# A change to a kernel

A Trainium2 kernel in Tile. Each change is traced through the code before it is run; then its result is given, and at the end why.

## The inputs

From the reference program:

~~~python
D_MODEL = 1024
BATCH = 1
SEQ = 1024
DEPTH = 1
D_MIX = D_MODEL
D_SGU = D_MIX // 2
SGU_GROUPS = 4
SGU_GROUP_DIM = D_SGU // SGU_GROUPS
CHUNK = 128
N_HEADS = 8
HEAD_DIM = (D_MIX - D_SGU) // N_HEADS
N_KV_HEADS = 2
GQA_GROUP = N_HEADS // N_KV_HEADS
ROT_DIM = HEAD_DIM // 4
ROPE_THETA = 500000.0
IDX_HEADS = 8
IDX_DIM = 64
TOPK_MAX = 256
Q_BLOCK = 128
D_FF = 4 * D_MODEL
EPS = 1e-6
COL_SIZES = (D_SGU, D_SGU,
             N_HEADS * HEAD_DIM,
             N_KV_HEADS * HEAD_DIM,
             N_KV_HEADS * HEAD_DIM,
             IDX_HEADS * IDX_DIM,
             IDX_DIM,
             IDX_HEADS)
D_IN = sum(COL_SIZES)
kernel_name = "hybrid_sgu_dsa_block"
_first_inputs = setup_inputs
_narrow_inputs = setup_inputs
~~~

The reference program's inputs, by name, type and shape:

~~~text
x: float32 [1, 1024, 1024]
c: float32 [1, 1024]
positions: int32 [1, 1024]
w_ada: float32 [1, 1024, 6144]
b_ada: float32 [1, 6144]
g_pre_mix: float32 [1, 1024]
w_in: float32 [1, 1024, 2376]
g_sgu_v: float32 [1, 512]
w_spatial: float32 [1, 4, 128, 128]
b_spatial: float32 [1, 4, 128]
g_out_sgu: float32 [1, 512]
g_out_attn: float32 [1, 512]
w_out: float32 [1, 1024, 1024]
g_post_mix: float32 [1, 1024]
g_pre_ffn: float32 [1, 1024]
w_ff1: float32 [1, 1024, 4096]
w_ff2: float32 [1, 4096, 1024]
g_post_ffn: float32 [1, 1024]
~~~

## The kernel

This version passes the check below. Parts that the changes do not touch are left out, as marked.

~~~python
import math
from contextlib import ExitStack
import concourse.bass as bass
import concourse.tile as tile
from concourse import mybir
from concourse._compat import with_exitstack
from concourse.masks import make_identity
F32 = mybir.dt.float32
F32R = mybir.dt.float32r
BF = mybir.dt.bfloat16
I32 = mybir.dt.int32
I16 = mybir.dt.int16
U16 = mybir.dt.uint16
AF = mybir.ActivationFunctionType
OP = mybir.AluOpType
PSUM = bass.MemoryType.PSUM
P = 128
S = 1024
D = 1024
NB = 8
KD = 8
DFF = 4096
EPS = 1e-6
TOPK = 256
NEG = -3.0e38
BIG = float(2.0 ** 100)
SGN = -2147483648
INV_FREQ = [float.fromhex(h) for h in (
    "0x1.0000000000000p+0", "0x1.8d275e0000000p-3", "0x1.3411900000000p-5", "0x1.ddee9c0000000p-8",
    "0x1.72ba440000000p-10", "0x1.1f91f00000000p-12", "0x1.be21880000000p-15", "0x1.5a0f4e0000000p-17")]
C_U, C_V, C_Q, C_K, C_VAL, C_QI, C_KI = 0, 512, 1024, 1536, 1664, 1792, 2304
@with_exitstack
def trunk(ctx, tc, x, c, positions, w_ada, b_ada, g_pre_mix, w_in, g_sgu_v, w_spatial, b_spatial,
          g_out_sgu, g_out_attn, w_out, g_post_mix, g_pre_ffn, w_ff1, w_ff2, g_post_ffn, out):
    nc = tc.nc
    V, A, G, T = nc.vector, nc.scalar, nc.gpsimd, nc.tensor
# ... lines 37 to 40 left out
    def nm(s):
        uid[0] += 1
        return f"{s}_{uid[0]}"
    def bcast_rows(src, n, parts=P):
        return bass.AP(tensor=src.tensor, offset=src.offset, ap=[[0, parts], [1, n]])
    def rows(src, r0, n):
        return bass.AP(tensor=src.tensor, offset=src.offset + r0 * P, ap=[[P, n], [1, P]])
    cst = ctx.enter_context(tc.tile_pool(name="cst", bufs=1))
    hm = ctx.enter_context(tc.tile_pool(name="hm", bufs=2))
    wp = ctx.enter_context(tc.tile_pool(name="wp", bufs=12))
    rp = ctx.enter_context(tc.tile_pool(name="rp", bufs=2))
    ps = ctx.enter_context(tc.tile_pool(name="ps", bufs=2, space=PSUM))
    def p_mm():
        return ps.tile([P, 512], F32, tag="mm", name=nm("mm"))
    def p_tr():
        return ps.tile([P, 512], F32, tag="tr", name=nm("tr"), bufs=3)
    def p_lg():
        return ps.tile([P, 512], F32, tag="lg", name=nm("lg"), bufs=3)
    def ct(shape, dt, name):
        return cst.tile(shape, dt, tag=name, name=name)
    def push(name, side="left"):
        st = ExitStack()
        return st, st.enter_context(tc.tile_pool(name=name, bufs=1, side=side, reuse_waits="tile"))
    def stage(n):
        tc.cur_priority = n * 100000
    def after(ins, prev):
        if prev is not None:
            tc.add_manual_dep(ins.ins, prev.ins.name,
                              mybir.DependencyInfo(mybir.DependencyClass.NoSync, mybir.DependencyReason.DATA),
                              reason="in this order")
    stage(1)
    ident = ct([P, P], F32, "ident")
    make_identity(nc, ident)
    ones = ct([P, 1], F32, "ones")
    V.memset(ones, 1.0)
    mhalf = ct([P, 8], F32, "mhalf")
    V.memset(mhalf, -0.5)
    def rstd_of(dst, ss, n):
        w = ss.shape[-1]
        V.tensor_scalar(dst, ss, 1.0 / n, EPS, op0=OP.mult, op1=OP.add)
        G.tensor_tensor(dst, dst, mhalf[:, :w], op=OP.pow)
    mid_stack, mid = push("mid")
    KS = mid.tile([P, 2, S], F32R, name="KS")
    VV = mid.tile([P, NB, 2, 64], F32, name="VV")
    boff = [P * (b * (b + 1) // 2) for b in range(NB)]
    soff = {b: boff[b] - boff[2] for b in range(2, NB)}
    o0_dram = nc.dram_tensor("o0_scratch", [S, 512], F32, kind="Internal").ap()
    ya_dram = nc.dram_tensor("ya_scratch", [S, 512], F32, kind="Internal").ap()
    b_stack, bp = push("bp", "right")
    BI = bp.tile([P, P * 36], BF, name="BI")
    k_stack, kp = push("kp", "right")
    KI = kp.tile([P, S], F32R, name="KI")
    t0_stack, t0 = push("t0")
    crow = t0.tile([8, P], F32, name="crow")
    nc.scalar.dma_start(crow, rows(c, 0, 8))
    NR = 92
    rtile = t0.tile([NR, P], F32, name="rtile")
    posr = t0.tile([8, P], I32, name="posr")
    XT = {}
    def load_x(j):
        XT[j] = wp.tile([P, D], F32, tag="w", name=nm("x"))
        nc.sync.dma_start(XT[j], x2d[j * P:(j + 1) * P, :])
    ADB = [hm.tile([P, KD, 2, 512], F32, tag="hm", name=nm("ada")) for _ in range(2)]
    def load_ada(h, ks):
        for k in ks:
            nc.sync.dma_start(ADB[h][:, k], w_ada[k * P:(k + 1) * P, :2048].rearrange(
                "p (g n) -> p g n", g=2)[:, :, h * 512:h * 512 + 512])
# ... lines 108 to 130 left out
    def ada_cols(dst, acc):
        p = p_mm()
        for e in range(8):
            T.matmul(p[:, e:e + 1], acc[:, e * P:(e + 1) * P], ones, start=True, stop=True)
        V.tensor_copy(dst, p[:, :8])
    mod1 = ct([P, 2, 8], F32, "mod1")
    G1 = ct([P, 8], F32, "G1")
    SH1 = ct([P, 8], F32, "SH1")
    PEK = (0, 2)
    def ada_first(h):
        ks = slice(4 * h, 4 * h + 4)
        p = p_lg()
        acc = t0.tile([P, 1024], F32, tag="adacc", name=nm("adacc"), bufs=2)
        tile_of = [ADB[h][:, k].rearrange("p g n -> p (g n)") for k in range(KD)]
        np_ = PEK[h]
        for k in range(np_, KD):
            if k == np_:
                V.tensor_scalar(acc, tile_of[k], cact[:, k:k + 1], None, op0=OP.mult)
            else:
                V.scalar_tensor_tensor(acc, tile_of[k], cact[:, k:k + 1], acc, op0=OP.mult, op1=OP.add)
        src = [(tile_of[k], cact[:, k:k + 1]) for k in range(np_)] + [(acc, ones)]
        first = None
        for i, (t, r) in enumerate(src):
# ... lines 154 to 165 left out
    def load_w(src, k0, parts, scale=None, nk=2, vec=False, tile_of=None):
        n = sum(q[2] for q in parts)
        r = rp.tile([P, nk, 512], F32, tag="raw", name=nm("raw"))
        for at, col, w in parts:
            nc.sync.dma_start(r[:, :, at:at + w],
                              src[k0 * P:(k0 + nk) * P, col:col + w].rearrange("(k p) n -> p k n", p=P))
        res = []
        for i in range(nk):
            t = tile_of(k0 + i) if tile_of else wp.tile([P, 2, 512], F32R, tag="w", name=nm("w"))
            split_w(t[:, 0, :n], t[:, 1, :n], r[:, i, :n], None if scale is None else scale[:, k0 + i:k0 + i + 1], vec)
            res.append(t)
        return res
    def split_w(hi, lo, r, scale, vec=False):
        if scale is None:
            if vec:
                V.tensor_copy(hi, r)
            else:
                A.activation(hi, r, AF.Copy)
            G.tensor_tensor(lo, r, hi.bitcast(F32), op=OP.subtract)
        else:
            A.activation(hi, r, AF.Copy, scale=scale)
            V.scalar_tensor_tensor(lo, r, scale, hi.bitcast(F32), op0=OP.mult, op1=OP.subtract)
    def w_chunk(src, parts, scale=None, vec=False, tile_of=None):
        res = []
        for k0 in range(0, KD, 2):
            res += load_w(src, k0, parts, scale, vec=vec, tile_of=tile_of)
        return res
    CS = ct([P, 2, 8, 16], F32, "CS")
    def rotary():
        posf = t0.tile([8, P], F32, name="posf")
# ... lines 196 to 198 left out
        ang = t0.tile([P, 8, 8], F32, name="ang")
        for f in range(8):
            V.tensor_scalar(ang[:, :, f], pp[:, :8], INV_FREQ[f], None, op0=OP.mult)
        MAGIC = 1.5 * 2.0 ** 23
        c1, c2 = 6.28125, 2029.0 / 2.0 ** 20
        c3 = 2 * math.pi - c1 - c2
        for i, (turn, add) in enumerate(((0.25, math.pi / 2), (0.0, 0.0))):
            n_ = t0.tile([P, 64], F32, name=nm("n"))
# ... lines 207 to 210 left out
            r_ = t0.tile([P, 64], F32, name=nm("r"))
# ... lines 212 to 220 left out
    xT = [t0.tile([P, KD, 512], F32, tag="xT", name=nm("xT"), bufs=2) for _ in range(2)]
    hT = [hm.tile([P, 2, KD, 512], F32R, tag="hm", name=nm("hT")) for _ in range(2)]
    ssx = ct([P, 8], F32, "ssx")
    rsx = ct([P, 8], F32, "rsx")
    def pre_norm(j):
        xt = XT[j]
        jk = t0.tile([P, 1024], BF, tag="jk", name=nm("jk"), bufs=1)
        A.activation(jk, xt, AF.Square, accum_out=ssx[:, j:j + 1])
        rstd_of(rsx[:, j:j + 1], ssx[:, j:j + 1], D)
        V.tensor_scalar(xt, xt, rsx[:, j:j + 1], None, op0=OP.mult)
# ... lines 231 to 240 left out
    def modulate(hh, ks=range(KD), tok=slice(0, 512)):
        for k in ks:
            g, sh = G1[:, k:k + 1], SH1[:, k:k + 1]
            f = t0.tile([P, 512], F32, tag="hf", name=nm("hf"), bufs=2)[:, :tok.stop - tok.start]
            V.tensor_scalar(f, xT[hh][:, k, tok], g, sh, op0=OP.mult, op1=OP.add)
            hi = hT[hh][:, 0, k, tok]
            A.activation(hi, xT[hh][:, k, tok], AF.Identity, scale=g, bias=sh)
            (G if k % 4 in (1, 3) else V).tensor_tensor(hT[hh][:, 1, k, tok], f, hi.bitcast(F32), op=OP.subtract)
    def proj(p, j, wt, n, ks=range(KD)):
        h, t = hT[j // 4], (j % 4) * P
        for k in ks:
            lh, ll = h[:, 0, k, t:t + P], h[:, 1, k, t:t + P]
            T.matmul(p[:, :n], lh, wt[k][:, 0, :n], start=k == 0, stop=False)
            T.matmul(p[:, :n], lh, wt[k][:, 1, :n], start=False, stop=False)
            T.matmul(p[:, :n], ll, wt[k][:, 0, :n], start=False, stop=k == KD - 1)
    def rope(t, j, nh, pool):
        q = t.rearrange("p (h e) -> p h e", h=nh)[:, :, 0:16]
        a = pool.tile([P, 8, 16], F32, tag="ropea", name=nm("ra"), bufs=1)[:, :nh]
        b = pool.tile([P, 8, 16], F32, tag="ropeb", name=nm("rb"), bufs=1)[:, :nh]
        cb = CS[:, 0, j, None, :].to_broadcast([P, nh, 16])
        sb = CS[:, 1, j, None, :].to_broadcast([P, nh, 16])
        G.tensor_tensor(a, q, cb, op=OP.mult)
        G.tensor_tensor(b, q, sb, op=OP.mult)
        G.tensor_tensor(q[:, :, 0:8], a[:, :, 0:8], b[:, :, 8:16], op=OP.subtract)
        G.tensor_tensor(q[:, :, 8:16], a[:, :, 8:16], b[:, :, 0:8], op=OP.add)
    def dup_T(p, t, heads):
        for i, h in enumerate(heads):
            T.transpose(p[:, i * P:(i + 1) * P], t[:, h].rearrange("p w e -> p (w e)"), ident)
    WI = ct([P, NB, 8], F32, "WI")
    C1P = [(0, C_K, 128), (128, C_KI, 72), (200, C_VAL, 128)]
    wC1 = []
    for k0 in (0, 2):
        wC1 += load_w(w_in, k0, C1P, vec=True)
    load_ada(1, range(4))
    ada_first(0)
    for k0 in (4, 6):
        wC1 += load_w(w_in, k0, C1P, vec=True)
    load_ada(1, range(4, KD))
    for j in range(4, NB):
        load_x(j)
    for j in range(4):
# ... lines 282 to 287 left out
    rotary()
    for j in range(4, NB):
        pre_norm(j)
    stage(2)
    modulate(0, range(4, KD))
    for j in range(NB):
# ... lines 294 to 303 left out
        kv = t0.tile([P, 3, 2, 64], F32, tag="kv", name=nm("kv"), bufs=2)
# ... lines 305 to 317 left out
    def q_stack(pool, q, grp, qs):
        qd = pool.tile([P, 4, 2, 64], F32, tag="qd", name=nm("qd"), bufs=1)
        qv = q[:, grp * 256:grp * 256 + 256].rearrange("p (h e) -> p h e", h=4)
        G.tensor_copy(qd, qv[:, :, None, :].to_broadcast([P, 4, 2, 64]))
        pt = p_tr()
        dup_T(pt, qd, range(4))
        A.activation(qs[:, 0], pt, AF.Copy)
        V.tensor_tensor(qs[:, 1], pt, qs[:, 0].bitcast(F32), op=OP.subtract)
        return qs
    def chunks(n):
        m = -(-n // 512)
        return [(i * (n // m), n // m) for i in range(m)]
    t0_stack.close()
    sc_stack, scp = push("scp")
    SC = scp.tile([P, P * 33], F32, name="SC")
    u_stack, up = push("up")
    gvb = up.tile([P, 512], F32, name="gvb")
    nc.sync.dma_start(gvb, bcast_rows(g_sgu_v, 512))
    wsp = wp.tile([P, 4, P], F32, tag="w", name="wsp")
    nc.sync.dma_start(wsp, w_sp.rearrange("g t s -> t g s"))
    G.affine_select(out=wsp, in_=wsp, compare_op=OP.is_ge, fill=0.0, base=0, pattern=[[0, 4], [-1, P]],
                    channel_multiplier=1)
    WM = up.tile([P, 4, P], F32, name="WM")
    pw = p_tr()
    for g in range(4):
        T.transpose(pw[:, g * P:(g + 1) * P], wsp[:, g, :], ident)
    A.activation(WM.rearrange("p a b -> p (a b)"), pw, AF.Copy)
    G.memset(BI[:, :boff[2]], 0.0)
    for b in range(2):
        e = boff[b + 1]
        G.affine_select(out=BI[:, e - P:e], in_=BI[:, e - P:e], compare_op=OP.is_ge, fill=-BIG, base=0,
                        pattern=[[-1, P]], channel_multiplier=1)
    i_stack, ip = push("ip", "right")
    stage(3)
    spare = up.tile([P, 1024], BF, name="spare")
    wC0 = w_chunk(w_in, [(0, C_QI, 512)])
    QI = {}
    IB = (7, 6, 5, 4, 3, 2)
    def qi_proj(b):
        p = p_mm()
        proj(p, b, wC0, 512)
        QI[b] = ip.tile([P, 512], F32, tag="qi", name=nm("qi"), bufs=2)
        A.activation(QI[b], p, AF.Copy)
        rope(QI[b], b, 8, kp)
    def index(b):
        n = P * (b + 1)
        sc = SC[:, soff[b]:soff[b] + n]
        ch = chunks(n)
        for grp in range(2):
            qs = q_stack(ip, QI[b], grp, ip.tile([P, 2, 512], F32R, tag="qs", name=nm("qs"), bufs=2))
            for h4 in range(4):
                h = grp * 4 + h4
                r = ip.tile([P, 1024], F32, tag="relu", name=nm("relu"), bufs=2)
                for c0, w in ch:
                    pl = p_lg()
                    for q in range(2):
                        T.matmul(pl[:, :w], qs[:, q, h4 * P:(h4 + 1) * P], KI[:, c0:c0 + w], start=q == 0, stop=q == 1)
                    A.activation(r[:, c0:c0 + w], pl[:, :w], AF.Relu)
                if h == 0:
                    V.tensor_scalar(sc, r[:, :n], WI[:, b, h:h + 1], None, op0=OP.mult)
                else:
                    V.scalar_tensor_tensor(sc, r[:, :n], WI[:, b, h:h + 1], sc, op0=OP.mult, op1=OP.add)
        G.affine_select(out=sc[:, n - P:], in_=sc[:, n - P:], compare_op=OP.is_ge, fill=NEG, base=0,
                        pattern=[[-1, P]], channel_multiplier=1)
    for i, b in enumerate(IB):
        if i == 0:
            qi_proj(IB[0])
            qi_proj(IB[1])
            qi_proj(IB[2])
        elif i + 2 < len(IB):
            qi_proj(IB[i + 2])
        index(b)
    i_stack.close()
    k_stack.close()
    q_st, qp = push("qp", "right")
    p2_stack, p2 = push("p2", "right")
    mod2 = ct([P, 32], F32, "mod2")
    def ada_sum(g):
        acc = wp.tile([P, 1024], F32, tag="w", name=nm("adacc"))
        for k in range(KD):
            t = wp.tile([P, 1024], F32, tag="w", name=nm("ada"))
            nc.sync.dma_start(t, w_ada[k * P:(k + 1) * P, g * 1024:g * 1024 + 1024])
            if k == 0:
                V.tensor_scalar(acc, t, cact[:, 0:1], None, op0=OP.mult)
            else:
                V.scalar_tensor_tensor(acc, t, cact[:, k:k + 1], acc, op0=OP.mult, op1=OP.add)
        return acc
    G2 = ct([P, 8], F32, "G2")
    SH2 = ct([P, 8], F32, "SH2")
    gate = ct([P, 2, 8], F32, "gate")
    ADA = {}
    def ada_use(g):
        m = mod2[:, (g - 2) * 8:(g - 2) * 8 + 8]
        ada_cols(m, ADA[g])
        if g == 3:
            V.tensor_tensor(SH2, m, cols[:, 32:40], op=OP.add)
        elif g == 4:
            V.scalar_tensor_tensor(G2, m, 1.0, cols[:, 40:48], op0=OP.add, op1=OP.add)
            V.tensor_tensor(G2, G2, cols[:, 56:64], op=OP.mult)
        else:
            i, b0, g0 = (0, 24, 76) if g == 2 else (1, 48, 84)
            V.tensor_tensor(gate[:, i], m, cols[:, b0:b0 + 8], op=OP.add)
            V.tensor_tensor(gate[:, i], gate[:, i], cols[:, g0:g0 + 8], op=OP.mult)
    def gate_rows(dst, i):
        for hh in range(2):
            p = p_tr()
            for k in range(4):
                T.matmul(p[:, k * P:(k + 1) * P], gate[:, i, hh * 4 + k:hh * 4 + k + 1].to_broadcast([P, P]), ident,
                         start=True, stop=True)
            A.activation(dst[:, hh * 512:hh * 512 + 512], p, AF.Copy)
    stage(4)
    ssv = ct([P, NB, 4], F32, "ssv")
    ssa = ct([P, NB, 2], F32, "ssa")
    def gating(cc, j, p):
        uv = up.tile([P, 512], F32, tag="uv", name=nm("uv"), bufs=2)
        ge = A.activation(uv, p, AF.Gelu_apprx_tanh)
        vn = up.tile([P, 2, P], F32, tag="vn", name=nm("vn"), bufs=2)
        ss = ssv[:, j, 2 * cc:2 * cc + 2]
        for i in range(2):
            v = uv[:, 256 + i * P:256 + (i + 1) * P]
            V.tensor_tensor_reduce(vn[:, i], v, v, scale=1.0, scalar=0.0, op0=OP.mult, op1=OP.add,
                                   accum_out=ss[:, i:i + 1])
        rstd_of(ss, ss, P)
        pg = p_mm()
        ya = up.tile([P, 2, P], F32, tag="ya", name=nm("ya"), bufs=2)
        for i in range(2):
            g = 2 * cc + i
            v = uv[:, 256 + i * P:256 + (i + 1) * P]
            V.scalar_tensor_tensor(vn[:, i], v, ss[:, i:i + 1], gvb[:, g * P:g * P + P], op0=OP.mult, op1=OP.mult)
            T.matmul(pg[:, i * P:(i + 1) * P], WM[:, g], vn[:, i], start=True, stop=True)
            V.scalar_tensor_tensor(ya[:, i], pg[:, i * P:(i + 1) * P], cols[:, 72 + g:73 + g],
                                   uv[:, i * P:(i + 1) * P], op0=OP.add, op1=OP.mult)
        A.activation(vn.rearrange("p a b -> p (a b)"), ya.rearrange("p a b -> p (a b)"), AF.Square,
                     accum_out=ssa[:, j, cc:cc + 1])
        nc.sync.dma_start(ya_dram[j * P:(j + 1) * P, 256 * cc:256 * cc + 256], ya.rearrange("p a b -> p (a b)"))
        return ge
    pend = []
    for cc in range(2):
        wt = w_chunk(w_in, [(0, C_U + 256 * cc, 256), (256, C_V + 256 * cc, 256)])
        for j in range(NB):
            p = p_mm()
            proj(p, j, wt, 512)
            pend.append((cc, j, p))
            if len(pend) > 1:
                gating(*pend.pop(0))
    wQ = w_chunk(w_in, [(0, C_Q, 512)])
    QT = {}
    OB = (0, 7, 1, 6, 5, 4, 3, 2)
    def q_proj(b):
        p = p_mm()
        proj(p, b, wQ, 512)
        QT[b] = qp.tile([P, 512], F32, tag="q", name=nm("q"), bufs=8)
        A.activation(QT[b], p, AF.Copy)
        rope(QT[b], b, 8, qp)
    for b in OB:
        q_proj(b)
        if pend:
            last_gelu = gating(*pend.pop(0))
    stage(5)
    PRI = ((7, 400000), (6, 405000), (5, 415000), (4, 445000), (3, 455000), (2, 460000))
    nth = ct([P, 8], F32, "nth")
    for k in range(8):
        G.memset(nth[:, k:k + 1], float(k + 1))
    spare2 = up.tile([P, 7 * P], mybir.dt.int8, name="spare2")
    ON_ACT = (6, 4, 3)
    ST = {}
    for b in range(2, NB):
        f, i = ct([P, 25], F32, f"self{b}"), ct([P, 4], I32, f"seli{b}")
        ST[b] = [f[:, k:k + 1] for k in range(8)] + [f[:, 8:16], f[:, 16:24]] + [i[:, k:k + 1] for k in range(4)]
    def score(b):
        return SC[:, soff[b]:soff[b] + P * (b + 1)]
    def count(b, thr, dst):
        V.tensor_scalar(BI[:, boff[b]:boff[b] + P * (b + 1)], score(b), thr, None, op0=OP.is_ge, op1=OP.add, accum_out=dst)
    def search(u, top, tf, cnt, kd, kk):
        V.memset(tf, float(1 << top))
        for k in range(top, -1, -1):
            V.tensor_scalar(spare[:, :u.shape[-1]], u, tf, None, op0=OP.is_ge, op1=OP.add, accum_out=cnt)
            V.tensor_scalar(kk, cnt, kd, float(1 << k), op0=OP.is_ge, op1=OP.mult)
            V.scalar_tensor_tensor(tf, tf, -float(1 << (k - 1) if k else 1), kk, op0=OP.add, op1=OP.add)
    def search_signs(u, top, tf, cnt, kd, kk, kq):
        n = u.shape[-1]
        V.tensor_scalar(kq, kd, 2.0, -float(n), op0=OP.mult, op1=OP.add)
        V.memset(tf, 0.5 - float(1 << top))
        for k in range(top, -1, -1):
            A.activation(spare2[:, :n], u, AF.Sign, bias=tf, scale=1.0, accum_out=cnt)
            V.tensor_scalar(kk, cnt, kq, float(1 << k), op0=OP.is_ge, op1=OP.mult)
            V.scalar_tensor_tensor(tf, tf, float(1 << (k - 1) if k else 1), kk, op0=OP.add, op1=OP.subtract)
        V.tensor_scalar(tf, tf, -1.0, 0.5, op0=OP.mult, op1=OP.add)
    def select(b):
        n = P * (b + 1)
        cnt, sg, kk, kd, tf, kq, lf, more, top8, pick, th, lo, hi, rest = ST[b]
        sc = score(b)
        jb = BI[:, boff[b]:boff[b] + n]
        count(b, 0.0, cnt)
        V.tensor_scalar(sg, cnt, TOPK - 0.5, 2.0, op0=OP.is_ge, op1=OP.mult)
        V.tensor_scalar(sg, sg, 1.0, None, op0=OP.subtract)
        a = (2 * TOPK - 1 - n) / 2.0
        V.tensor_scalar(kd, sg, a, n - TOPK + 1 + a, op0=OP.mult, op1=OP.add)
        V.tensor_scalar(jb, sc.bitcast(BF).rearrange("p (n two) -> p n two", two=2)[:, :, 1], sg, None, op0=OP.mult)
        u = jb.bitcast(I16)
        if b in ON_ACT:
            search_signs(u, 14, tf, cnt, kd, kk, kq)
        else:
            search(u, 14, tf, cnt, kd, kk)
        V.tensor_copy(hi, tf)
        V.tensor_scalar(spare[:, :n], u, tf, None, op0=OP.is_gt, op1=OP.add, accum_out=cnt)
        V.tensor_tensor(kd, kd, cnt, op=OP.subtract)
        V.scalar_tensor_tensor(jb.bitcast(U16), u, tf, sc.bitcast(U16).rearrange("p (n two) -> p n two", two=2)[:, :, 0],
                               op0=OP.is_equal, op1=OP.mult)
        v = jb.bitcast(U16)
        V.max(out=top8, in_=v)
        V.tensor_scalar(more, kd, 8.0, None, op0=OP.is_gt)
        V.tensor_scalar(pick, nth, kd, None, op0=OP.is_equal)
        V.tensor_tensor_reduce(pick, pick, top8, scale=1.0, scalar=0.0, op0=OP.mult, op1=OP.add, accum_out=lf)
        p = p_tr()
        T.matmul(p[:1, :1], more, ones, start=True, stop=True)
        V.tensor_copy(rest[:1], p[:1, :1])
        with tc.tile_critical():
            r = V.value_load(rest[:1])
            with V.If(r > 0):
                search(v, 15, lf, cnt, kd, kk)
        V.tensor_copy(lo, lf)
        V.scalar_tensor_tensor(th, hi, 16, lo, op0=OP.logical_shift_left, op1=OP.bitwise_or)
        V.tensor_tensor(tf, th.bitcast(F32), sg, op=OP.mult)
        lt = BI[:, boff[b]:boff[b] + n]
        eq = up.tile([P, 1024], BF, tag="uv", name=nm("eq"), bufs=2)[:, :n]
        V.tensor_scalar(lt, sc, tf, None, op0=OP.is_lt, op1=OP.add, accum_out=cnt)
        V.tensor_scalar(eq, sc, tf, BIG, op0=OP.is_equal, op1=OP.mult)
        V.tensor_tensor_scan(sc, eq, eq, 0.0, op0=OP.add, op1=OP.max)
        V.tensor_scalar(cnt, cnt, float(TOPK - n), BIG, op0=OP.add, op1=OP.mult)
        V.tensor_tensor(cnt, cnt, sc[:, n - 1:n], op=OP.add)
        V.scalar_tensor_tensor(eq, sc, cnt, eq, op0=OP.is_gt, op1=OP.mult)
        V.scalar_tensor_tensor(lt, lt, -BIG, eq, op0=OP.mult, op1=OP.subtract)
    for b, pri in PRI:
        tc.cur_priority = pri
        select(b)
    u_stack.close()
    sc_stack.close()
    stage(6)
    o_stack, op_ = push("op")
    gout = cols[:, 64:72]
    sso = ct([P, NB, 2], F32, "sso")
    mT = {}
    rsa = ct([P, NB], F32, "rsa")
    ssb = ct([P, NB], F32, "ssb")
    rsb = ct([P, NB], F32, "rsb")
    mxs = ct([P, 2, NB, 8], F32, "mxs")
    sms = ct([P, NB, 8], F32, "sms")
    def merge_T(j, half, src):
        h, t = j // 4, (j % 4) * P
        if h not in mT:
            mT[h] = hm.tile([P, 2, KD, 512], F32R, tag="hm", name=nm("mT"))
        p = p_tr()
        for i in range(4):
            T.transpose(p[:, i * P:(i + 1) * P], src[:, i * P:(i + 1) * P], ident)
        p4 = p.rearrange("p (k t) -> p k t", k=4)
        hi = mT[h][:, 0, half * 4:half * 4 + 4, t:t + P]
        A.activation(hi, p4, AF.Copy)
        V.tensor_tensor(mT[h][:, 1, half * 4:half * 4 + 4, t:t + P], p4, hi.bitcast(F32), op=OP.subtract)
    units = [(b, grp, pair) for b in OB for grp in range(2) for pair in range(2)]
    QS, LT, YB, PO, FM = {}, {}, {}, {}, {}
    def logits(u):
        b, grp, pair = units[u]
        ch = chunks(P * (b + 1))
        bias = BI[:, boff[b]:boff[b] + P * (b + 1)]
        for h2 in range(2):
            h4 = pair * 2 + h2
            h = grp * 4 + h4
            L = wp.tile([P, 1024], F32, tag="w", name=nm("L"))[:, :P * (b + 1)]
            top = 3e38
            for i, (c0, cw) in enumerate(ch):
                pl = p_lg()[:, :cw]
                for q in range(2):
                    T.matmul(pl, QS[b, grp][:, q, h4 * P:(h4 + 1) * P], KS[:, grp, c0:c0 + cw], start=q == 0, stop=q == 1)
                V.tensor_tensor_reduce(L[:, c0:c0 + cw], pl, bias[:, c0:c0 + cw], scale=-0.125, scalar=top,
                                       op0=OP.add, op1=OP.min, accum_out=mxs[:, i, b, h:h + 1])
                top = mxs[:, i, b, h:h + 1]
            ex = A.activation(L, L, AF.Exp, scale=-1.0, bias=top, accum_out=sms[:, b, h:h + 1])
            after(ex, last_gelu)
            LT[u, h2] = L
    def values(u):
        b, grp, pair = units[u]
        ns = b + 1
        if pair == 0:
            PO[b, grp] = p_mm()
        po = PO[b, grp]
        for s0 in range(0, ns, 2):
            cnt_s = min(2, ns - s0)
            pt = probs_T(u, s0, cnt_s)
            e = p2.tile([P, 512], F32, tag="pT", name=nm("pT"), bufs=2)
            wd = cnt_s * 256
            A.activation(e[:, :wd], pt[:, :wd], AF.Copy)
            for si in range(cnt_s):
                for h2 in range(2):
                    o = (pair * 2 + h2) * 64
                    first = pair == 0 and s0 + si + h2 == 0
                    mm = T.matmul(po[:, o:o + 64], e[:, (si * 2 + h2) * P:(si * 2 + h2 + 1) * P], VV[:, s0 + si, grp],
                                  start=first, stop=pair == 1 and s0 + si == ns - 1 and h2 == 1)
                    if first:
                        FM[b, grp] = mm
                    else:
                        after(mm, FM[b, grp])
        if pair == 1:
            normed(yb_of(b)[:, grp * 256:grp * 256 + 256].rearrange("p (h e) -> p h e", h=4),
                   po[:, :256].rearrange("p (h e) -> p h e", h=4), b, grp * 4, 4)
    def probs_T(u, s0, cnt_s):
        pt = p_tr()
        for si in range(cnt_s):
            for h2 in range(2):
                T.transpose(pt[:, (si * 2 + h2) * P:(si * 2 + h2 + 1) * P],
                            LT[u, h2][:, (s0 + si) * P:(s0 + si + 1) * P], ident)
        return pt
    def yb_of(b):
        if b not in YB:
            YB[b] = p2.tile([P, 512], F32, tag="yb", name=nm("yb"), bufs=3)
        return YB[b]
    def normed(dst, src, b, h, n):
        V.reciprocal(sms[:, b, h:h + n], sms[:, b, h:h + n])
        V.tensor_tensor(dst, src, sms[:, b, h:h + n, None].to_broadcast([P, n, 64]), op=OP.mult)
    def finish(b):
        yb = YB[b]
        jb = p2.tile([P, 512], BF, tag="jb", name=nm("jb"), bufs=1)
        A.activation(jb, yb, AF.Square, accum_out=ssb[:, b:b + 1])
        rstd_of(rsb[:, b:b + 1], ssb[:, b:b + 1], 512)
        V.tensor_scalar(yb, yb, rsb[:, b:b + 1], None, op0=OP.mult)
        merge_T(b, 1, yb)
    def finish_a(b):
        ya = p2.tile([P, 512], F32, tag="yb", name=nm("ya"), bufs=3)
        nc.sync.dma_start(ya, ya_dram[b * P:(b + 1) * P, :])
        V.tensor_tensor(rsa[:, b:b + 1], ssa[:, b, 0:1], ssa[:, b, 1:2], op=OP.add)
        rstd_of(rsa[:, b:b + 1], rsa[:, b:b + 1], 512)
        V.tensor_scalar(ya, ya, rsa[:, b:b + 1], None, op0=OP.mult)
        merge_T(b, 0, ya)
    def stack_for(u):
        if u < len(units) and units[u][2] == 0:
            b, grp, _ = units[u]
            QS[b, grp] = q_stack(p2, QT[b], grp, wp.tile([P, 2, 512], F32R, tag="w", name=nm("qs")))
    def oproj(p, j, wt):
        h, t = mT[j // 4], (j % 4) * P
        for k in range(KD):
            lh, ll = h[:, 0, k, t:t + P], h[:, 1, k, t:t + P]
            T.matmul(p, lh, wt[k][:, 0], start=k == 0, stop=False)
            T.matmul(p, lh, wt[k][:, 1], start=False, stop=False)
            T.matmul(p, ll, wt[k][:, 0], start=False, stop=k == KD - 1)
    def oproj0(j):
        p = p_mm()
        oproj(p, j, WO[0])
        o0 = p2.tile([P, 512], F32, tag="yb", name=nm("o0"), bufs=3)
        A.activation(o0, p, AF.Copy)
        jk = p2.tile([P, 512], BF, tag="jb", name=nm("jk"), bufs=1)
        A.activation(jk, o0, AF.Square, accum_out=sso[:, j, 0:1])
        nc.sync.dma_start(o0_dram[j * P:(j + 1) * P, :], o0)
    WO = {}
    def wo_tile(k):
        if k < 6:
            return op_.tile([P, 2, 512], F32R, tag="wo", name=nm("wo"), bufs=6)
        return wp.tile([P, 2, 512], F32R, tag="w", name=nm("wo"))
    stack_for(0)
    logits(0)
    stack_for(2)
    for u, (b, grp, pair) in enumerate(units):
        if u + 1 < len(units):
            logits(u + 1)
        values(u)
        stack_for(u + 3)
        if u % 4 == 2:
            finish_a(b)
        if u in (24, 28):
            ada_use(u // 4 - 4)
        if u in (20, 24, 28):
            ADA[u // 4 - 3] = ada_sum(u // 4 - 3)
        if u % 4 == 0 and u:
            finish(OB[u // 4 - 1])
        if u == 14:
            WO[0] = w_chunk(w_out, [(0, 0, 512)], gout, tile_of=wo_tile)
        if u >= 19 and u % 2:
            oproj0(OB[(u - 19) // 2])
    finish(OB[-1])
    oproj0(OB[-1])
    ada_use(4)
    o_stack.close()
    p2_stack.close()
    q_st.close()
    b_stack.close()
    mid_stack.close()
    stage(8)
    late = ctx.enter_context(tc.tile_pool(name="late", bufs=1, side="left", reuse_waits="tile"))
    g2b = late.tile([P, D], F32, name="g2b")
    fa_stack, fa = push("fa", "right")
    TT2 = fa.tile([P, 2, 4, 512], F32R, name="TT2")
    TT3 = fa.tile([P, 2, 4, 512], F32R, name="TT3")
    fc_stack, fc = push("fc")
    l2_stack, l2 = push("l2")
    g1b = l2.tile([P, D], F32, name="g1b")
    gate_rows(g1b, 0)
    def split(hi, lo, src, eng):
        A.activation(hi, src, AF.Copy)
        eng.tensor_tensor(lo, src, hi.bitcast(F32), op=OP.subtract)
    rso = ct([P, NB], F32, "rso")
    ss2 = ct([P, NB], F32, "ss2")
    rs2 = ct([P, NB], F32, "rs2")
    HB = {}
    def h2_block(j, y):
        t = (j % 4) * P
        hh = j // 4
        if hh not in HB:
            HB[hh] = hm.tile([P, 2, KD, 512], F32R, tag="hm", name=nm("hb"))
        f = y.rearrange("p (k t) -> p k t", k=KD)
        for half in range(2):
            ks = slice(half * 4, half * 4 + 4)
            p = p_tr()
            for i in range(4):
                k = half * 4 + i
                T.transpose(p[:, i * P:(i + 1) * P], y[:, k * P:(k + 1) * P], ident)
            if half == 0:
                for i in range(4):
                    A.activation(f[:, i, :], p[:, i * P:(i + 1) * P], AF.Identity, scale=G2[:, i:i + 1],
                                 bias=SH2[:, i:i + 1])
            else:
                V.tensor_tensor(f[:, ks], p.rearrange("p (k t) -> p k t", k=4), G2[:, ks, None].to_broadcast([P, 4, P]),
                                op=OP.mult)
                G.tensor_tensor(f[:, ks], f[:, ks], SH2[:, ks, None].to_broadcast([P, 4, P]), op=OP.add)
        tk = slice(t, t + P)
        if hh == 0:
            for half in range(2):
                ks = slice(half * 4, half * 4 + 4)
                split(HB[0][:, 0, ks, tk], HB[0][:, 1, ks, tk], f[:, ks], V)
            return
        b11 = [HB[0][:, q, 0:4, tk].bitcast(F32) for q in range(2)]
        t1 = l2.tile([P, 4, P], F32, tag="t1", name=nm("t1"), bufs=1)
        V.tensor_tensor(t1, f[:, 0:4], b11[0], op=OP.subtract)
        V.tensor_tensor(t1, t1, b11[1], op=OP.subtract)
        split(HB[1][:, 0, 0:4, tk], HB[1][:, 1, 0:4, tk], t1, V)
        split(HB[1][:, 0, 4:8, tk], HB[1][:, 1, 4:8, tk], f[:, 4:8], V)
        G.tensor_tensor(f[:, 0:4], f[:, 4:8], f[:, 0:4], op=OP.subtract)
        split(TT3[:, 0, :, tk], TT3[:, 1, :, tk], f[:, 0:4], V)
        G.tensor_tensor(f[:, 4:8], f[:, 4:8], t1, op=OP.subtract)
        split(TT2[:, 0, :, tk], TT2[:, 1, :, tk], f[:, 4:8], V)
    wo = w_chunk(w_out, [(0, 512, 512)], gout)
    for j in range(NB):
        xt = l2.tile([P, D], F32, tag="x", name=nm("x"), bufs=4)
        nc.sync.dma_start(xt, x2d[j * P:(j + 1) * P, :])
        o0 = l2.tile([P, 512], F32, tag="o0", name=nm("o0"), bufs=2)
        nc.sync.dma_start(o0, o0_dram[j * P:(j + 1) * P, :])
        p = p_mm()
        oproj(p, j, wo)
        x1 = l2.tile([P, D], F32, tag="x1", name=nm("x1"), bufs=2)
        A.activation(x1[:, 0:512], p, AF.Square, accum_out=sso[:, j, 1:2])
        V.tensor_tensor(rso[:, j:j + 1], sso[:, j, 0:1], sso[:, j, 1:2], op=OP.add)
        rstd_of(rso[:, j:j + 1], rso[:, j:j + 1], D)
        V.scalar_tensor_tensor(x1[:, 0:512], o0, rso[:, j:j + 1], g1b[:, 0:512], op0=OP.mult, op1=OP.mult)
        V.scalar_tensor_tensor(x1[:, 512:], p, rso[:, j:j + 1], g1b[:, 512:], op0=OP.mult, op1=OP.mult)
        V.tensor_tensor(x1, x1, xt, op=OP.add)
        nc.sync.dma_start(out2d[j * P:(j + 1) * P, :], x1)
        A.activation(xt, x1, AF.Square, accum_out=ss2[:, j:j + 1])
        rstd_of(rs2[:, j:j + 1], ss2[:, j:j + 1], D)
        V.tensor_scalar(xt, x1, rs2[:, j:j + 1], None, op0=OP.mult)
        h2_block(j, xt)
    l2_stack.close()
    stage(9)
    fd_stack, fd = push("fd")
    TT4 = fd.tile([P, 2, 4, 512], F32R, name="TT4")
    NP = DFF // (2 * P)
    x_dram = {i: nc.dram_tensor(f"x_scratch{i}", [P, NP, 512], F32, kind="Internal").ap() for i in range(1, 8)}
    BANK = (p_lg, p_tr, p_mm, p_lg, p_tr, p_mm, p_lg, p_tr)
    nbank = [0]
    def bank():
        nbank[0] += 1
        return BANK[(nbank[0] - 1) % 8]()
    B11, B21 = (HB[0][:, :, i * 4:i * 4 + 4] for i in range(2))
    T1, B22 = (HB[1][:, :, i * 4:i * 4 + 4] for i in range(2))
    def ctile():
        return fc.tile([P, 512], F32, tag="c", name=nm("c"), bufs=4)
    def wtile():
        return wp.tile([P, 2, 4, P], F32R, tag="w", name=nm("w"))
    def load_w1(pi):
        r = []
        for kh in range(2):
            t = rp.tile([P, 4, 2 * P], F32, tag="raw", name=nm("raw"))
            nc.sync.dma_start(t, w1[kh * 512:(kh + 1) * 512, pi * 2 * P:(pi + 1) * 2 * P].rearrange(
                "(k p) n -> p k n", p=P))
            r.append(t)
        return {(fi, kh): r[kh][:, :, fi * P:(fi + 1) * P] for fi in range(2) for kh in range(2)}
    def wsplit(src, eng):
        t = wtile()
        split(t[:, 0], t[:, 1], src, eng)
        return t
    def product(p, a, b, start=True, stop=True, more=False):
        ms = []
        for k in range(4):
            ms.append(T.matmul(p, a[:, 0, k], b[:, 0, k], start=start and k == 0, stop=False, skip_group_check=more))
            ms.append(T.matmul(p, a[:, 0, k], b[:, 1, k], start=False, stop=False, skip_group_check=more))
            ms.append(T.matmul(p, a[:, 1, k], b[:, 0, k], start=False, stop=stop and k == 3, skip_group_check=more))
        return ms[0], ms[-1]
    def store_x(i, pi, f):
        nc.sync.dma_start(x_dram[i][:, pi], f)
    def dtile():
        return fd.tile([P, 512], F32, tag="d", name=nm("d"), bufs=7)
    def store_sums(pi, a00, a01, a10, a11):
        x5, x6, x3 = dtile(), dtile(), dtile()
        V.tensor_tensor(x5, a10, a11, op=OP.add)
        store_x(5, pi, x5)
        V.tensor_tensor(x6, x5, a00, op=OP.subtract)
        store_x(6, pi, x6)
        V.tensor_tensor(a10, a00, a10, op=OP.subtract)
        store_x(7, pi, a10)
        V.tensor_tensor(x3, a01, x6, op=OP.subtract)
        store_x(3, pi, x3)
    def relu2(f, src):
        V.scalar_tensor_tensor(f, src, 0.0, src, op0=OP.max, op1=OP.mult)
    NF = 2
    part, AW, F0 = {}, {}, {}
    for pi in range(NF):
        raw = load_w1(pi)
        AW[pi] = {key: wsplit(raw[key], G) for key in raw}
        for fi in range(2):
            p = bank()
            product(p, AW[pi][fi, 0], B11)
            part[pi, fi] = ctile()
            A.activation(part[pi, fi], p, AF.Copy)
            p = bank()
# ... lines 839 to 854 left out
    for k in range(4):
        t = fd.tile([P, 512], F32, tag="s", name=nm("t4"), bufs=4)
# ... lines 857 to 860 left out
    def stile():
        return fd.tile([P, 4, P], F32, tag="s", name=nm("s"), bufs=4)
# ... lines 863 to 867 left out
        V.tensor_tensor(s1, a21, a22, op=OP.add)
        s2 = stile()
        V.tensor_tensor(s2, s1, a11, op=OP.subtract)
# ... lines 871 to 873 left out
        V.tensor_tensor(s3, a11, a21, op=OP.subtract)
# ... lines 875 to 878 left out
        V.tensor_tensor(s4, a12, s2, op=OP.subtract)
        w[3] = wsplit(s4, V)
        return w
    BP = {1: B11, 5: T1, 6: TT2, 7: TT3, 4: TT4, 2: B21, 3: B22}
    pe_last = [None]
    def chained(p, w, i, start):
        first, last = product(p, w[i], BP[i], start=start, more=not start)
        after(first, pe_last[0])
        pe_last[0] = last
    def relu_sq(f, src):
        A.activation(f, src, AF.Relu)
        A.activation(f, f, AF.Square)
    def ends(pi, w, X, Y, u2, f11, f22):
        f21, f12 = dtile(), dtile()
        chained(X, w, 4, False)
        relu_sq(f21, X)
        store_x(2, pi, f21)
        chained(Y, w, 3, False)
        V.tensor_tensor(f12, u2, Y, op=OP.add)
        relu_sq(f12, f12)
        store_sums(pi, f11, f21, f12, f22)
    open_ = None
    for pi in range(NF, NP):
# ... lines 902 to 907 left out
        X, Y, Z = bank(), bank(), bank()
        p1, u2, u3 = ctile(), ctile(), ctile()
        f11, f22 = dtile(), dtile()
        chained(X, w, 1, True)
        A.activation(p1, X, AF.Copy)
        if open_:
            ends(*open_)
        chained(X, w, 6, False)
        A.activation(u2, X, AF.Copy)
        chained(Z, w, 2, True)
        V.tensor_tensor(f11, p1, Z, op=OP.add)
        relu_sq(f11, f11)
        store_x(1, pi, f11)
        chained(X, w, 7, False)
        A.activation(u3, X, AF.Copy)
        chained(Y, w, 5, True)
        V.tensor_tensor(f22, u3, Y, op=OP.add)
        relu_sq(f22, f22)
        store_x(4, pi, f22)
        open_ = (pi, w, X, Y, u2, f11, f22)
    ends(*open_)
    fa_stack.close()
    fd_stack.close()
    fc_stack.close()
    stage(10)
    fb0 = ctx.enter_context(tc.tile_pool(name="fb0", bufs=1, side="right", reuse_waits="tile"))
    fb = ctx.enter_context(tc.tile_pool(name="fb", bufs=1, side="right", reuse_waits="tile"))
    CC = hm.tile([P, 4, 4, 512], F32, tag="hm", name=nm("cc"))
    XX = hm.tile([P, 16, 512], F32, tag="hm", name=nm("xx"))
    GP = 8
    y6 = [XX[:, i] for i in range(GP)]
    x1s = XX[:, 8:16].rearrange("p (i t) n -> p i (t n)", i=4)
    rsf = ct([P, NB], F32, "rsf")
    sq = ct([P, NB, 2], F32, "sq")
    C11, C12, C21, C22 = range(4)
    ORDER = ((1, 0, True, C11), (2, 1, True, C11), (6, 0, False, C12), (5, 1, True, C22), (7, 0, False, C22),
             (3, 1, False, C12), (4, 0, False, C21))
    SETS = ((p_lg, p_tr, p_mm, p_lg), (p_tr, p_mm, p_lg, p_tr))
    seen = set()
    def load_b(pi, fi):
        t = (fb if fi else fb0).tile([P, 2, 512], F32, tag="b", name=nm("b"), bufs=GP)
        ft = 2 * pi + fi
        nc.sync.dma_start(t, w2[ft * P:(ft + 1) * P, :].rearrange("p (t n) -> p t n", t=2))
        return t
    def load_x(i, pi):
        t = rp.tile([P, 2, 512], F32, tag="raw", name=nm("rx"))
        nc.sync.dma_start(t, x_dram[i][:, pi:pi + 2])
        return t
    def fsplit(src):
        t = wp.tile([P, 2, 512], F32R, tag="w", name=nm("w"))
        split(t[:, 0], t[:, 1], src, V)
        return t
    def mms(p, t, x, y, start, stop, more):
        ms = []
        for n, (qa, qb) in enumerate(((0, 0), (0, 1), (1, 0))):
            ms.append(T.matmul(p, x[:, qa, t * P:(t + 1) * P], y[:, qb], start=start and n == 0, stop=stop and n == 2,
                               skip_group_check=more))
        after(ms[0], pe_last[0])
        pe_last[0] = ms[-1]
    def evacuate(q, t, p):
        c = CC[:, q, t]
        if (q, t) in seen:
            V.tensor_tensor(c, c, p, op=OP.add)
        else:
            seen.add((q, t))
            A.activation(c, p, AF.Copy)
    def quarter_done(q, t):
        j, dh, c = (q // 2) * 4 + t, q % 2, CC[:, q, t]
        jk = fb.tile([P, 512], BF, tag="jk", name=nm("jk"), bufs=2)
        A.activation(jk, c, AF.Square, accum_out=sq[:, j, dh:dh + 1])
        V.tensor_tensor(c, c, g2b[:, dh * 512:dh * 512 + 512], op=OP.mult)
    FIRST_HALF = (0, 1)
    OUT_ROWS = {}
    def half_row(j):
        i = FIRST_HALF[j // 4]
        V.tensor_scalar(rsf[:, j:j + 1], sq[:, j, i:i + 1], 1.0 / D, EPS, op0=OP.mult, op1=OP.add)
    def row_in(j):
        OUT_ROWS[j] = x1s[:, j % 4]
        nc.sync.dma_start(OUT_ROWS[j], out2d[j * P:(j + 1) * P, :])
    def row_done(j):
        i = 1 - FIRST_HALF[j // 4]
        r = rsf[:, j:j + 1]
        V.tensor_scalar(r, sq[:, j, i:i + 1], 1.0 / D, r, op0=OP.mult, op1=OP.add)
        G.tensor_tensor(r, r, mhalf[:, :1], op=OP.pow)
        for dh in range(2):
            a, xh = CC[:, (j // 4) * 2 + dh, j % 4], OUT_ROWS[j][:, dh * 512:dh * 512 + 512]
            V.scalar_tensor_tensor(a, a, r, xh, op0=OP.mult, op1=OP.add)
            nc.sync.dma_start(out2d[j * P:(j + 1) * P, dh * 512:dh * 512 + 512], a)
    NG = NP // GP
# ... lines 997 to 1045 left out
_INS = ["x", "c", "positions", "w_ada", "b_ada", "g_pre_mix", "w_in", "g_sgu_v", "w_spatial", "b_spatial",
        "g_out_sgu", "g_out_attn", "w_out", "g_post_mix", "g_pre_ffn", "w_ff1", "w_ff2", "g_post_ffn"]
_OUTS = [((1, 1024, 1024), "float32")]
def kernel(**inputs):
# ... lines 1050 to 1056 left out
    for name in _INS:
        a = _np.ascontiguousarray(inputs[name])
        arrays[f"in_{name}_dram"] = a
        args.append(nc.dram_tensor(f"in_{name}_dram", a.shape, _mybir.dt.from_np(a.dtype), kind="ExternalInput").ap())
    for i, (shape, dtype) in enumerate(_OUTS):
        dt = _mybir.dt.from_np(_np.dtype(dtype))
        args.append(nc.dram_tensor(f"out_{i}_dram", shape, dt, kind="ExternalOutput").ap())
    with _tile.TileContext(nc, schedule_with_timeline_sim=True) as tc:
        trunk(tc, *args)
    r = _run(nc, [arrays], core_ids=[0])
    return r.results[0]["out_0_dram"]
~~~

## The check

Each version is built for the chip and then run in the instruction-level simulator with its race detector on. The run must end, and the outputs must be finite and agree with the reference within bounds. A version can fail by a data race, a semaphore race, a deadlock, NaN or inf, wrong values, a read of memory that it has not written, or a refusal by the build. The simulator fills memory that was never written with NaN and refuses most reads of bytes that still belong to an earlier tile. Tile gives a tile its slot at its first write; tiles of one tag take their slots in the order in which the code first writes them, while other ready work may be reordered; a deadlock over slots is found when the kernel is built. The race detector takes semaphore waits and drains, with what follows from them, as order. Queue order serves between TensorE's matmuls and transposes, except in the row-tile case below; on another engine it does not order a compute instruction's write after an earlier compute instruction's read, whatever the distance. It also counts as data races, when nothing orders them, two engines on one PSUM bank and 32-partition quadrant, reads included; two matmuls from different row tiles of one tiling mode into one bank and quadrant; and two Pool instructions in which different Q7 cores both read or both write the same 16 partitions, the cores being counted from each operand's start partition. A wait on an engine's compute instruction covers its earlier compute instructions. Most reads of SBUF or PSUM bytes last written under another tensor's name are refused, padding included.

## Change 1, to the kernel above

~~~diff
--- before.py
+++ after.py
@@ -526,7 +526,7 @@
                                op0=OP.is_equal, op1=OP.mult)
         v = jb.bitcast(U16)
         V.max(out=top8, in_=v)
-        V.tensor_scalar(more, kd, 8.0, None, op0=OP.is_gt)
+        V.tensor_scalar(more, kd, 0.0, None, op0=OP.is_gt)
         V.tensor_scalar(pick, nth, kd, None, op0=OP.is_equal)
         V.tensor_tensor_reduce(pick, pick, top8, scale=1.0, scalar=0.0, op0=OP.mult, op1=OP.add, accum_out=lf)
         p = p_tr()
~~~

### Trace

1. The diff has one hunk, in `select(b)`. `V.tensor_scalar(more, kd, 8.0, ...)` becomes `V.tensor_scalar(more, kd, 0.0, ...)`. It touches `more`, a [P, 1] column of `self{b}`. Through `more` it reaches the `p_tr` sum, `rest`, the register `r`, and the body of `V.If(r > 0)`. No shape, tag, bank or tile changes.

2. What are the values of `kd` at this line? For n = 1024, a = (511 - 1024)/2 = -256.5. With sg = 1, kd = -256.5 + 769 - 256.5 = 256. With sg = -1, kd = 256.5 + 769 - 256.5 = 769, which is n - 255. For b = 2, n = 384, a = 63.5: sg = 1 gives 63.5 + 129 + 63.5 = 256, and sg = -1 gives 129. Both are correct ranks, from the top in the positive case and from the top of the negated scores otherwise.

3. The first search leaves in `tf` the largest t with count(u >= t) >= kd. `hi` copies it, and count(u > t) is below kd. After `V.tensor_tensor(kd, kd, cnt, op=OP.subtract)`, kd is therefore at least 1 in every row. `more` was 1 only in rows with more than eight ranks left to resolve; it is now 1 in all 128 rows.

4. The sum: `T.matmul(p[:1, :1], more, ones, ...)` contracts 128 partitions of 1.0 and gives 128, exact in fp32. `V.tensor_copy(rest[:1], p[:1, :1])` converts that to I32. `r > 0` holds for each of b = 7, 6, 5, 4, 3, 2, so the body runs six times. The immediate 0.0 is as legal as 8.0.

5. Does the body give a right answer in rows with kd <= 8? `search(v, 15, lf, cnt, kd, kk)` starts with a memset of `lf` to 32768. At k = 15, a pass gives 32768 - 16384 + 32768 = 49152 and a failure gives 16384. At a middle trip, k = 8, the step is -128, plus 256 on a pass. At k = 0 a pass leaves the value and a failure subtracts 1. The end value is the largest t with count(v >= t) >= kd, with 0 as the floor.

6. `v` holds the low halves where u equals `hi`, and 0 elsewhere. At least kd entries match, so the kd-th largest of `v` is the kd-th low half of the matches, zeros included. The old path took `pick`, where `nth` equals kd, times `top8`: the kd-th of the eight largest. For kd from 1 to 8 both give the same integer, below 65536 and exact in fp32. For kd above 8, `pick` is all zero and the search is needed; it was already taken for the whole block when one row asked. Negated rows use larger low bits as larger magnitude, matching u's order. The value closes.

7. Memory in the body: `spare[:, :u.shape[-1]]` spans at most 1024 of 1024 elements. `v` is a view of `BI`, written as `jb.bitcast(U16)` just before. `cnt`, `kd` and `kk` have been written, and `lf` is set by the memset. Nothing unwritten or out of bounds is read. The body does not overwrite `kd`, so all 16 trips compare with the same rank.

8. Is the body ordered? Its instructions are all on VectorE. `lf` is read by the count and rewritten by `V.scalar_tensor_tensor(tf, tf, ...)`; `cnt` is rewritten on the next trip. The Trainium skill warns that VectorE's DRAIN does not make a same-engine read-after-write safe, and the check does not accept queue order for a write after a read. Ordering must come from waits or drains generated inside `tc.tile_critical()`. The printed body shows none by hand, and how the builder orders instructions there is not printed. The body's instructions are unchanged and already compiled, but whether the earlier check took the branch on its inputs cannot be settled here. This remains a risk, not a demonstrated race.

9. Who else touches these bytes? The score tile and this block's `BI` range belong to this selection until `logits` reads the final bias. `spare` is shared between blocks, on VectorE in `search` and in the count after it. The critical section and its accesses exist whichever way the branch goes, so dependencies around it do not change with the constant. No other engine enters the body, so there is no partial branch.

10. Cost and termination: six times 16 trips of three Vector instructions plus a memset, all finite. No slot is allocated in the branch, so no slot cycle arises.

11. The change forces an exact fallback that yields the same low halves. The riskiest access is the rewriting of `lf` and `cnt` inside the branch. Its value closes through `V.memset(tf, float(1 << top))` and the bisection; its ordering rests on the critical section. A pass is the forecast, with a data race there as the main alternative.

Verdict before the run: it passes the check (chance of passing: 82 in 100).

### Result

The version failed with a data race.

~~~text
RaceCondition: Single-core race (core 0)
READ(self7_2762) without proper synchronization with prior op WRITE(self7_2762) which is DVE instruction #282, but this READ is only synchronized with DVE instructions through #281.
Prior Instruction I-2832 : DVE Memset out=[dt.float32@self7_2762_set+6:[[25, 128], [1, 1]]] mode=Const constant=1191182336 
Current Instruction I-2833 : DVE TensorScalarPtr out=[dt.bfloat16@spare_903_set:[[1024, 128], [1, 1024]], dt.float32@self7_2762_set:[[25, 128], [1, 1]]] in=[dt.uint16@BI_87_set+3584:[[4608, 128], [1, 1024]], dt.float32@self7_2762_set+6:[[25, 128], [1, 1]]] op0=AluOpType.is_ge reverse0=False op1=AluOpType.add reverse1=False apply_transpose=False is_tensor_scalar_addr=False is_scalar_tensor_tensor=False is_tensor_tensor_scan=False negate_second_output=False 
~~~

## Trying a fix

Step 8 found this ordering hazard: `self7_2762` at +6 is `lf`, DVE #282 its memset (I-2832), and I-2833 the first count, synchronized only through #281. The forced `V.If` body needs waits between dependent instructions. Tile supplies them if `search` runs unconditionally outside `tc.tile_critical()`.

~~~diff
--- before.py
+++ after.py
@@ -533,8 +533,5 @@
         T.matmul(p[:1, :1], more, ones, start=True, stop=True)
         V.tensor_copy(rest[:1], p[:1, :1])
-        with tc.tile_critical():
-            r = V.value_load(rest[:1])
-            with V.If(r > 0):
-                search(v, 15, lf, cnt, kd, kk)
+        search(v, 15, lf, cnt, kd, kk)
         V.tensor_copy(lo, lf)
         V.scalar_tensor_tensor(th, hi, 16, lo, op0=OP.logical_shift_left, op1=OP.bitwise_or)
~~~

`more` is 1 in every row, so the unconditional call keeps the forced search. Its 49 instructions take the same form as the first `search`, where Tile orders the memset, counts and updates. The sum into `rest` stays but is unread. No slot or tile is added. The remaining risk is a different schedule, because other ready work can now interleave with the search; tracked dependencies and the unchanged tile order make a failure unlikely. Chance of passing: 88 in 100.

The patched version passed the check.

The pass confirms that `search(v, 15, lf, cnt, kd, kk)` runs in order and gives right values once Tile orders it; the patched version was not run on a chip. The patch cures the fault and keeps the forced search. It gives up the runtime branch, leaving the sum into `rest` and the `pick` reduction into `lf` without effect. No other critical section is printed.

## Why change 1 failed

Inside `tc.tile_critical()` synchronization is the author's to write, and queue order alone does not make a VectorE read follow an earlier write. The 8.0 gate likely protected these lines, leaving the body untaken on the test inputs. The Trainium skill, on VectorE, reports a `[P,1]` scalar operand read stale without a semaphore, so a chip may be exposed too; this memset pair was not run there.

The trace in hindsight. Step 8 reached the place and left it open: "Ordering must come from waits or drains generated inside `tc.tile_critical()`". It allowed that the builder might supply them, though a critical section is meant for custom synchronization and the printed body has none. It also cited the skill's warning on DRAIN, then called the matter "a risk, not a demonstrated race". It named the rewrites of `lf` and `cnt`, but not the pair that failed, the memset of `lf` and the first count.

Steps 3 and 4, which hold, had already made the branch certain. Joined with step 8, they put that pair on the executed path. If the earlier check had not taken the branch, the earlier pass said nothing about the body.

Step 9 looked at dependencies around the section, while the hazard lay inside it. Step 11's "its ordering rests on the critical section" is false, because the section supplied no order for this pair.

To carry over. When a change makes a branch inside a critical section likelier or certain to be taken, check that a wait or drain, or what follows from one, orders each dependent pair of compute instructions in it; between compute instructions queue order serves only for TensorE's matmuls and transposes, except in the row-tile case. An earlier pass may never have executed the body.
